# A change to a kernel

A Trainium2 kernel in Tile. Each change is traced through the code before it is run; then its result is given, and at the end why.

## The inputs

From the reference program:

~~~python
D_MODEL = 2048
BATCH = 1
SEQ = 256
DEPTH = 1
CHUNK = 64
PLE_DIM = 256
DN_HEADS = 16
DN_HEAD_DIM = 128
DN_WIDTH = DN_HEADS * DN_HEAD_DIM
SHORT_CONV = 4
CONV_CH = D_MODEL
CONV_KERNEL = 31
N_BRANCHES = 2
EPS = 1e-6
IN_SIZES = (3 * DN_WIDTH,
            DN_WIDTH,
            DN_HEADS,
            DN_HEADS,
            2 * CONV_CH,
            CONV_CH,
            N_BRANCHES * D_MODEL)
IN_COLS = sum(IN_SIZES)
DEPTH_2 = 2
N_MEM = 256
N_A_LAYERS = DEPTH_2 // 2
N_B_LAYERS = DEPTH_2 - N_A_LAYERS
HEAD_DIM = 128
MIX_WIDTH = D_MODEL
MEM_HEADS = 4
MEM_WIDTH = MEM_HEADS * HEAD_DIM
BRANCH_WIDTH = MIX_WIDTH - MEM_WIDTH
POOL_WINDOWS = (2, 4, 8, 16)
N_POOL_GROUPS = len(POOL_WINDOWS)
POOL_GROUP = BRANCH_WIDTH // N_POOL_GROUPS
MOBA_HEADS = BRANCH_WIDTH // HEAD_DIM
MOBA_BLOCK = 256
MOBA_TOPK = 3
Q_CHUNK = 64
IN_WIDTH = 2 * BRANCH_WIDTH + 2 * MEM_WIDTH
DEEPNORM_ALPHA = (2 * DEPTH_2) ** 0.25
DEEPNORM_BETA = (8 * DEPTH_2) ** -0.25
LN_EPS = 1e-5
def setup_inputs(seed=0):
    out = dict(first_inputs(seed))
    for name, value in second_inputs(seed + 1).items():
        if name != "x":
            out[name + "_2"] = value
    return out
def setup_inputs(seed=0):
    import zlib
    import numpy as np
    out = dict(_drawn_inputs(seed))
    spreads = {}
    factors = {'b_gate': 8.0,
     'b_dw': 3.751,
     'ln_g': 2.9,
     'ln_b': 8.0,
     'pool_scale_2': 23.804,
     'g_dn_out': 2.844,
     'mem_2': 3.883,
     'w_mem_kv_2': 3.765}
    for name, (base, spread) in spreads.items():
        noise = np.random.default_rng([zlib.crc32(name.encode()), seed]).standard_normal(out[name].shape)
        drawn = base * np.exp(spread * noise) if base else spread * noise
        out[name] = __import__('jax').numpy.asarray(drawn.astype(out[name].dtype))
    for name, factor in factors.items():
        out[name] = (out[name] * factor).astype(out[name].dtype)
    return out
~~~

## The kernel

This version passes the check below. Parts that the changes do not touch are left out, as marked.

~~~python
import math
from contextlib import ExitStack
import concourse.bass as bass
import concourse.tile as tile
from concourse import mybir
from concourse.masks import make_identity
from concourse._compat import with_exitstack
F32 = mybir.dt.float32
F32R = mybir.dt.float32r
AF = mybir.ActivationFunctionType
OP = mybir.AluOpType
PSUM = bass.MemoryType.PSUM
DRAM = bass.MemoryType.DRAM
D = 2048
T = 256
KT = D // 128
NP = KT // 2
HEADS = 16
ALPHA = 4.0 ** 0.25
HSCALE = 128.0 ** -0.5
NTILES = 57
def R(ap):
    return ap.bitcast(F32R)
class Split:
    def __init__(self, wide=False):
        self.wide = wide
        self.t = [None] * KT
    def at(self, kt, part):
        if self.wide:
            return self.t[kt][:, part]
        return self.t[kt // 2 * 2 + part][:, kt % 2]
    def hi(self, kt):
        return R(self.at(kt, 0))
    def lo(self, kt):
        return R(self.at(kt, 1))
    def both(self, kt):
        return R(self.t[kt]).rearrange("p a b -> p (a b)")
    def pieces(self, p):
        if self.wide:
            return [(self.at(2 * p + i, 0), self.at(2 * p + i, 1), i) for i in range(2)]
        return [(self.t[2 * p], self.t[2 * p + 1], slice(0, 2))]
class Meter:
    def __init__(self, eng, cost):
        self.eng, self.cost, self.used = eng, cost, 0.0
    def __getattr__(self, name):
        f = getattr(self.eng, name)
        def g(*a, **k):
            o = k.get("out", a[0] if a else None)
            n = 1
            for d in o.shape[1:]:
                n *= d
            self.used += self.cost(name, n, a)
            return f(*a, **k)
        return g
def dve_cost(name, n, a):
    return 0.07 + 1.04e-3 * n
def pe_cost(name, n, a):
    if name == "transpose":
        return 0.107
    return max(n / 2400 + 0.0025, 0.06) if a[1].dtype == F32R else max(n / 600, 0.2)
class Unit:
    def __init__(self, src, a, b, need=()):
        self.src, self.a, self.b = src, a, b
        self.parts = [[], [], [], []]
        self.need = need
        self.hook = None
@with_exitstack
def kernel_body(ctx: ExitStack, tc: tile.TileContext, I, out, dbg=None):
    nc = tc.nc
    PE, ACT, DVE = Meter(nc.tensor, pe_cost), nc.scalar, Meter(nc.vector, dve_cost)
    POOL, SP = nc.gpsimd, nc.sync
    cp = ctx.enter_context(tc.tile_pool(name="cp", bufs=1))
    sl = ctx.enter_context(tc.tile_pool(name="sl", bufs=3))
    wk = ctx.enter_context(tc.tile_pool(name="wk", bufs=NTILES))
    sm = ctx.enter_context(tc.tile_pool(name="sm", bufs=4))
    pm = ctx.enter_context(tc.tile_pool(name="pm", bufs=3, space=PSUM))
    px = ctx.enter_context(tc.tile_pool(name="px", bufs=5, space=PSUM))
    dr = ctx.enter_context(tc.tile_pool(name="dr", bufs=2, space=DRAM))
    ctx.enter_context(tc.manual_schedule())
    count = [0]
    def w(n="w"):
        count[0] += 1
        return wk.tile([128, 2, 256], F32, name=f"{n}_{count[0]}", tag="w")
    def small(cols):
        count[0] += 1
        return sm.tile([128, 32], F32, name=f"s_{count[0]}", tag="small", bufs=10)[:, 0:cols]
    def pside(shape):
        count[0] += 1
        n = 1
        for s in shape[1:]:
            n *= s
        t = px.tile([128, 512], F32, name=f"px_{count[0]}", tag="px")[:, 0:n]
        if len(shape) == 3:
            return t.rearrange("p (a b) -> p a b", a=shape[1])
        if len(shape) == 4:
            return t.rearrange("p (a b c) -> p a b c", a=shape[1], b=shape[2])
        return t
    ident = cp.tile([128, 128], F32)
    make_identity(nc, ident)
    triu = cp.tile([128, 128], F32)
    full = w("full")[:, 0, 0:128]
    POOL.memset(full, 1.0)
    POOL.memset(triu, 1.0)
    ones_r = cp.tile([128, 128], F32R)
    ones = ones_r.bitcast(F32)[:, 0:1]
    POOL.affine_select(out=triu, in_=triu, pattern=[[1, 128]], compare_op=OP.is_ge, fill=0.0,
                       base=0, channel_multiplier=-1)
    below = w("below")[:, 0, 0:128]
    POOL.memset(below, 1.0)
    POOL.affine_select(out=below, in_=below, pattern=[[-1, 128]], compare_op=OP.is_gt, fill=0.0,
                       base=0, channel_multiplier=1)
    strict = cp.tile([128, 128], F32R)
    consts = [below, full]
    below = full = None
    pwr = cp.tile([128, 8], F32)
    POOL.memset(pwr[:, 0:4], -0.5)
    POOL.memset(pwr[:, 4:8], 0.5)
    def col(t, c):
        return t[:, c:c + 1]
    side, back = [], []
    ready = set()
    def start(g):
        side.append([g, 0])
    def step(lst, s):
        if s[1] > 0:
            s[1] -= 1
            return
        try:
            k = next(s[0])
            s[1] = (k or 1) - 1
        except StopIteration:
            lst.remove(s)
    def pump():
        DVE.used = max(DVE.used - 0.75 * PE.used, -1.5)
        PE.used = 0.0
        for s in list(side):
            step(side, s)
        for s in list(back):
            step(back, s)
    def wait_for(key):
        while key not in ready:
            yield
    def require(keys):
        for k in keys:
            n = 0
            while k not in ready:
                pump()
                n += 1
                assert n < 5000, k
    units = []
    LOADS, SPLITS = 5, 2
    def load(u):
        count[0] += 1
        u.raw = sl.tile([128, u.a, u.b], F32, name=f"raw_{count[0]}", tag="raw", bufs=4)
        if u is units[0]:
            SP.dma_start(u.raw[:, 0:4], u.src[:, 0:4])
            SP.dma_start(u.raw[:, 4:8], u.src[:, 4:8])
        else:
            SP.dma_start(u.raw, u.src)
    def split_part(u, half, which="hl"):
        if half == 0 and "h" in which:
            count[0] += 1
            u.wh = sl.tile([128, u.a, u.b], F32R, name=f"wh_{count[0]}", tag="wh", bufs=3)
            u.wl = sl.tile([128, u.a, u.b], F32R, name=f"wl_{count[0]}", tag="wl", bufs=3)
        n = u.a * u.b // 2
# ... lines 166 to 205 left out
    def spread(u, fs):
        u.parts = [[] for _ in range(max(4, len(fs) // 3 if len(fs) > 16 else 4))]
        n = -(-len(fs) // len(u.parts))
        for i, f in enumerate(fs):
            u.parts[i // n].append(f)
    def add_halves(box, i, evac):
        t = box["sum"] = box.get("sum") or w("ad")
        ACT.activation(t[:, i], box[i][:, 0], AF.Copy)
        yield
        DVE.tensor_tensor(out=t[:, i], in0=t[:, i], in1=box[i][:, 1], op=OP.add)
        del box[i]
        if not (0 in box or 1 in box):
            yield from evac(t)
    def group(wt, c0, act, evac, key=(), row_major=False, each=None, hook=None, apart=False, wide=True):
        box = {}
        wide = wide and act.wide and not row_major
        for half in range(2):
            need = tuple(key)
            if each:
                need += tuple(f"{each}{p}" for p in range(half * 4, half * 4 + 4))
# ... lines 226 to 229 left out
            if not apart:
                order = [(half, k, i) for k in range(8) for i in range(2)]
                if wide:
                    order.sort(key=lambda x: x[2])
            elif half:
                order = [(1, k, 0) for k in range(8)] + [(h, k, 1) for h in range(2) for k in range(8)]
            else:
                order = [(0, k, 0) for k in range(8)]
            for h, k, i in order:
                def f(u, h=h, k=k, i=i):
# ... lines 240 to 247 left out
                    elif first:
                        count[0] += 1
                        t = pm.tile([128, 2, 256], F32, name=f"pm_{count[0]}", tag="pm")
                        box[i] = box[1] = t
# ... lines 252 to 283 left out
    def split_high(dst, p, src):
        for i in range(2):
            dst.t[2 * p + i] = w("sp")
        for hi, lo, i in dst.pieces(p):
            ACT.activation(R(hi), src[:, i], AF.Copy)
    def split_low(dst, p, src):
        for hi, lo, i in dst.pieces(p):
            DVE.tensor_tensor(out=R(lo), in0=src[:, i], in1=hi, op=OP.subtract)
    def split_act(dst, p, src):
        split_high(dst, p, src)
        split_low(dst, p, src)
    def split_late(dst, p, src, key):
        split_high(dst, p, src)
        yield
        split_low(dst, p, src)
        ready.add(key)
    def bcast_rows(cols, n):
        ps = pside([128, n, 128])
        for i in range(n):
            PE.transpose(ps[:, i, :], cols[:, i:i + 1].to_broadcast([128, 128]), ident)
        return ps
    def add_up(acc, src):
        if acc is not None:
            DVE.tensor_tensor(out=src, in0=acc, in1=src, op=OP.add)
        return src
    def channel_sums(acc):
        ps = pside([128, 2])
        for m in range(2):
            for i in range(2):
                PE.matmul(ps[:, m:m + 1], acc[:, i, m * 128:(m + 1) * 128], ones,
                          start=(i == 0), stop=(i == 1))
        return ps
    def rstd(dst, src, scale, eps):
        n = dst.shape[1]
        DVE.tensor_scalar(dst, src, scale, eps, op0=OP.mult, op1=OP.add)
        POOL.tensor_tensor(out=dst, in0=dst, in1=pwr[:, 0:n], op=OP.pow)
    def kview(ap):
        return ap.rearrange("(k p) c -> p k c", p=128)
    W_IN = kview(I["w_in"][0])
    W_A = kview(I["w_br_a"][0])
    W_B = kview(I["w_br_b"][0])
    W_O = kview(I["w_out"][0])
    W_PG = kview(I["w_ple_gate"][0])
    W_PP = kview(I["w_ple_proj"][0])
    W_IN2 = [kview(I["w_in_2"][i]) for i in range(2)]
    W_O2 = [kview(I["w_out_2"][i]) for i in range(2)]
    W_KV2 = [kview(I["w_mem_kv_2"][i]) for i in range(2)]
    W_KVS = kview(I["w_kv_shared_2"])
    C_ZA, C_BA, C_GA, C_GB, C_ZB, C_G = 6144, 8192, 8224, 10272, 12320, 14368
    V1 = cp.tile([128, 128], F32)
    V2 = cp.tile([128, 77], F32)
    WC = cp.tile([128, 192], F32)
    WD = cp.tile([128, 496], F32)
    G_PRE, B_DW, LN_G, LN_B, G_POST, G_PLE, B_GATE = 0, 16, 32, 48, 64, 80, 96
    LN_G2, LN_B2, POOL_S, G_DN = 0, 32, 64, 76
    def rows(ap):
        return ap.rearrange("(c p) -> c p", p=128)
    def load_vectors1():
        t = w("v1")[:, 0, 0:128]
        r0 = 0
        for ap in (I["b_dw"][0], I["ln_g"][0], I["ln_b"][0], I["g_post"][0],
                   I["g_ple"][0], I["b_gate"][0]):
            n = ap.shape[0] // 128
            SP.dma_start(t[r0:r0 + n, :], rows(ap))
            r0 += n
        return t
    def put_vectors1(t):
        ps = pside([128, 128])
        PE.transpose(ps[:, 16:128], t[0:112], ident[0:112, 0:112])
        DVE.tensor_copy(V1[:, 16:64], ps[:, 16:64])
        DVE.tensor_scalar(V1[:, 64:128], ps[:, 64:128], 0.5, None, op0=OP.mult)
    def vectors2():
        t = w("v2")[:, 0, 0:128]
        r0 = 0
        for ap in (I["ln_g_2"][0], I["ln_g_2"][1], I["ln_b_2"][0], I["ln_b_2"][1],
                   I["pool_scale_2"][0]):
            n = ap.shape[0] // 128
            SP.dma_start(t[r0:r0 + n, :], rows(ap))
            r0 += n
        SP.dma_start(t[r0:r0 + 1, :], rows(I["g_dn_out"][0]))
        wc = w("wc").rearrange("p a b -> p (a b)")
        src = I["w_conv_qkv"][0].rearrange("k (c p) -> (k c) p", p=128)
        for i in range(2):
            SP.dma_start(wc[0:96, i * 128:(i + 1) * 128], src[i * 96:(i + 1) * 96, :])
        wd = w("wd").rearrange("p a b -> p (a b)")
        src = I["w_dw"][0].rearrange("k (c p) -> (k c) p", p=128)
        for i in range(4):
            n = min(128, 496 - i * 128)
            SP.dma_start(wd[0:n, i * 128:(i + 1) * 128], src[i * 128:i * 128 + n, :])
        yield
        yield 6
        ps = pside([128, 512])
        PE.transpose(ps[:, 0:77], t[0:77, :], ident[0:77, 0:77])
        for i in range(2):
            PE.transpose(ps[:, 128 + i * 96:128 + (i + 1) * 96], wc[0:96, i * 128:(i + 1) * 128],
                         ident[0:96, 0:96])
        DVE.tensor_copy(WC, ps[:, 128:320])
        DVE.tensor_copy(V2, ps[:, 0:77])
        DVE.tensor_scalar(V2[:, POOL_S:G_DN], ps[:, POOL_S:G_DN], 0.5, None, op0=OP.mult)
        DVE.tensor_scalar(col(V2, G_DN), ps[:, G_DN:G_DN + 1], -1.0, None, op0=OP.mult)
        ps = pside([128, 512])
        for i in range(4):
            n = min(128, 496 - i * 128)
            PE.transpose(ps[:, i * 128:i * 128 + n], wd[0:n, i * 128:(i + 1) * 128],
                         ident[0:n, 0:n])
        DVE.tensor_scalar(WD, ps[:, 0:496], 0.5, None, op0=OP.mult)
        ready.add("vec2")
    H = Split()
    def norm_in():
        xs, pss = [], {}
        def transposes(p):
            pss[p] = pside([128, 2, 256])
            for i in range(2):
                for m in range(2):
                    PE.transpose(pss[p][:, i, m * 128:(m + 1) * 128],
                                 xs[p][:, m, i * 128:(i + 1) * 128], ident)
        for p in range(NP):
            xs.append(w("x"))
            SP.dma_start(xs[p], token_pairs(I["x"][0], p))
            if p == 0:
                g = w("g")[0:16, 0, 0:128]
                ACT.dma_start(g, rows(I["g_pre"][0]))
        load(units[0])
        load(units[1])
        t1 = load_vectors1()
        ssq = small(16).rearrange("p (m k) -> p m k", m=2)
        for p in range(NP):
            junk = w("jk")
            ACT.activation(junk[:, 0], xs[p][:, 0], AF.Square, accum_out=ssq[:, 0, p:p + 1])
            DVE.scalar_tensor_tensor(junk[:, 1], xs[p][:, 1], 1.0, xs[p][:, 1], op0=OP.mult,
                                     op1=OP.mult, accum_out=ssq[:, 1, p:p + 1])
            if p == 0:
                ps = pside([128, 16])
                PE.transpose(ps, g, ident[0:16, 0:16])
                DVE.tensor_copy(V1[:, 0:16], ps)
            if p < 4:
                transposes(p)
        r = small(2)
        DVE.tensor_reduce(out=r, in_=ssq, op=OP.add, axis=mybir.AxisListType.X)
        rstd(r, r, 1.0 / D, 1e-6)
        ps = bcast_rows(r, 2)
        rb = w("rb")[:, 0]
        ACT.activation(rb, ps.rearrange("p a b -> p (a b)"), AF.Copy)
        for n in range(NP + 1):
            if n in (0, 1, 3, 5):
                split_part(units[n // 3], (n + 1) // 2 % 2, "h")
            if n > 0:
                p = n - 1
                if p < 4:
                    split_low(H, p, xs[p])
                for i in range(2 if p >= 4 else 0):
                    DVE.scalar_tensor_tensor(H.lo(2 * p + i), pss[p][:, i],
                                             col(V1, G_PRE + 2 * p + i), H.at(2 * p + i, 0),
                                             op0=OP.mult, op1=OP.subtract)
                del pss[p]
            for i in range(2 if 4 <= n < NP else 0):
                H.t[2 * n + i] = w("sp")
            for i in range(2 if n < NP else 0):
                c = col(V1, G_PRE + 2 * n + i)
                if n < 4:
                    DVE.scalar_tensor_tensor(xs[n][:, i], pss[n][:, i], c, rb, op0=OP.mult,
                                             op1=OP.mult)
                else:
                    ACT.activation(H.hi(2 * n + i), pss[n][:, i], AF.Copy, scale=c)
            if n < 4:
                split_high(H, n, xs[n])
            if 0 < n < 5:
                for m in range(2):
                    ACT.activation(xs[n + 3][:, m], xs[n + 3][:, m], AF.Copy, scale=r[:, m:m + 1])
            if 1 < n < 6:
                transposes(n + 2)
            if n in (0, 2, 4, 6):
                split_part(units[n // 4], n // 2 % 2, "l")
            if n > 0:
                yield
        put_vectors1(t1)
        ready.add("h7")
    gs = cp.tile([128, 2, HEADS], F32)
    bet = cp.tile([128, 2, HEADS], F32)
    gh = cp.tile([128, 2, HEADS], F32R)
    gl = cp.tile([128, 2, HEADS], F32)
    ekend = cp.tile([128, HEADS], F32)
    egc1 = cp.tile([128, HEADS], F32)
    def decays():
        raw = w("wba").rearrange("p a b -> p (a b)").rearrange("p (k c) -> p k c", c=32)
        SP.dma_start(raw, W_IN[:, :, C_BA:C_BA + 32])
        cst = w("abc").rearrange("p a b -> p (a b)")
        SP.dma_start(cst[:, 0:16], I["a_log"][0:1, :].to_broadcast([128, 16]))
        SP.dma_start(cst[:, 16:32], I["dt_bias"][0:1, :].to_broadcast([128, 16]))
        ACT.activation(ones_r, consts.pop(), AF.Copy)
        ACT.activation(strict, consts.pop(), AF.Copy)
        yield from wait_for("h7")
        wh = w("wbah").rearrange("p a b -> p (a b)").rearrange("p (k c) -> p k c", c=32)
        wl = w("wbal").rearrange("p a b -> p (a b)").rearrange("p (k c) -> p k c", c=32)
        ACT.activation(R(wh), raw, AF.Copy)
        DVE.tensor_tensor(out=R(wl), in0=raw, in1=wh, op=OP.subtract)
        yield 2
        ps = pside([128, 256])
        for kt in range(KT):
            PE.matmul(ps[0:32], R(wh)[:, kt], H.hi(kt), start=(kt == 0), stop=False)
            PE.matmul(ps[0:32], R(wh)[:, kt], H.lo(kt), start=False, stop=False)
            PE.matmul(ps[0:32], R(wl)[:, kt], H.hi(kt), start=False, stop=(kt == KT - 1))
            if kt % 4 == 3:
                yield
        ba = w("ba")[0:32, 0]
        ACT.activation(ba, ps[0:32], AF.Copy)
        yield
        ps = pside([128, 2, 32])
        for m in range(2):
            PE.transpose(ps[:, m], ba[:, m * 128:(m + 1) * 128], ident[0:32, 0:32])
        yield
        q = [cst[:, 64 + 32 * i:96 + 32 * i].rearrange("p (c h) -> p c h", c=2) for i in range(6)]
        ACT.activation(bet, ps[:, :, 0:16], AF.Tanh, scale=0.5)
        DVE.tensor_tensor(out=q[0], in0=ps[:, :, 16:32],
                          in1=cst[:, None, 16:32].to_broadcast([128, 2, 16]), op=OP.add)
        DVE.tensor_scalar(bet, bet, 0.5, 0.5, op0=OP.mult, op1=OP.add)
        DVE.scalar_tensor_tensor(q[1], q[0], -1.0, q[0], op0=OP.mult, op1=OP.max)
        ACT.activation(cst[:, 32:48], cst[:, 0:16], AF.Exp)
        ACT.activation(q[1], q[1], AF.Exp, scale=-1.0)
        yield
        DVE.tensor_scalar(q[2], q[1], 2.0, None, op0=OP.add)
        DVE.reciprocal(q[2], q[2])
        DVE.tensor_tensor(out=q[2], in0=q[1], in1=q[2], op=OP.mult)
        DVE.tensor_tensor(out=q[3], in0=q[2], in1=q[2], op=OP.mult)
        DVE.tensor_scalar(q[4], q[3], 1.0 / 17.0, None, op0=OP.mult)
        for d in (15, 13, 11, 9, 7, 5, 3):
            DVE.scalar_tensor_tensor(q[4], q[4], 1.0 / d, q[3], op0=OP.add, op1=OP.mult)
        DVE.scalar_tensor_tensor(q[4], q[4], 1.0, q[2], op0=OP.add, op1=OP.mult)
        DVE.tensor_scalar(q[0], q[0], 0.0, None, op0=OP.max)
        DVE.scalar_tensor_tensor(q[4], q[4], 2.0, q[0], op0=OP.mult, op1=OP.add)
        DVE.scalar_tensor_tensor(gs, q[4], -1.0,
                                 cst[:, None, 32:48].to_broadcast([128, 2, 16]),
                                 op0=OP.mult, op1=OP.mult)
        yield
        ACT.activation(gh, gs, AF.Copy)
        yield
        DVE.tensor_tensor(out=gl, in0=gs, in1=gh.bitcast(F32), op=OP.subtract)
        yield 3
        ps = pside([128, 2, 16])
        PE.matmul(ps[:, 0], strict.bitcast(F32), gs[:, 0], start=True, stop=True)
        PE.matmul(ps[:, 1], triu, gs[:, 1], start=True, stop=True)
        ACT.activation(ekend, ps[:, 0], AF.Exp)
        ACT.activation(egc1, ps[:, 1], AF.Exp)
        ready.add("gs")
    DT, ER = {}, {}
    def decay_tables(quads, key):
        yield from wait_for("gs")
        for qd in quads:
            mhs, mls = [], []
            for pr in (2 * qd, 2 * qd + 1):
                mh, ml = w("mh"), w("ml")
                mhs.append(mh)
                mls.append(ml)
                for e in range(4):
                    ACT.activation(R(mh[:, e // 2, e % 2 * 128:e % 2 * 128 + 128]), triu, AF.Copy,
                                   scale=gh.bitcast(F32)[:, e % 2, 2 * pr + e // 2:2 * pr + e // 2 + 1])
                g = gl[:, :, 2 * pr:2 * pr + 2].rearrange("p c h -> p h c")
                for c in range(2):
                    DVE.tensor_tensor(out=R(ml[:, :, c * 128:c * 128 + 128]),
                                      in0=triu[:, None, :].to_broadcast([128, 2, 128]),
                                      in1=g[:, :, c:c + 1].to_broadcast([128, 2, 128]), op=OP.mult)
            yield 6
            pss = []
            for i in range(2):
                ps = pside([128, 4, 128])
                PE.matmul(ps, strict, R(mhs[i]), start=True, stop=False)
                PE.matmul(ps, strict, R(mls[i]), start=False, stop=True)
                pss.append(ps)
            pe = pside([128, 4, 128])
            for i in range(2):
                for n, x in enumerate((mhs[i], mls[i])):
                    PE.matmul(pe[:, 2 * i:2 * i + 2], ones_r, R(x)[:, :, 128:256],
                              start=(i == 0 and n == 0), stop=(i == 1 and n == 1),
                              skip_group_check=True)
            er = w("er").rearrange("p a b -> p (a b)").rearrange("p (e j) -> p e j", e=4)
            for i in range(2):
                dt = w("dt").rearrange("p a b -> p (a b)").rearrange("p (e j) -> p e j", e=4)
                ACT.activation(dt, pss[i], AF.Exp)
                POOL.affine_select(out=dt, in_=dt, pattern=[[0, 4], [1, 128]],
                                   compare_op=OP.is_ge, fill=0.0, base=0, channel_multiplier=-1)
                DT[2 * qd + i] = dt
            ACT.activation(er, pe, AF.Exp)
            ER[qd] = er
            yield
        ready.add(key)
    KQ, VT = {}, {}
    def conv4(ps, ct, dsts):
        yield from wait_for("vec2")
        acc = w("acc")
        for i in range(2):
            ACT.activation(acc[:, i], ps[:, i], AF.Copy, scale=col(WC, 3 * 48 + ct + i))
        for s in (1, 2, 3):
            for i in range(2):
                DVE.scalar_tensor_tensor(acc[:, i, s:], ps[:, i, 0:T - s],
                                         col(WC, (3 - s) * 48 + ct + i), acc[:, i, s:],
                                         op0=OP.mult, op1=OP.add)
            yield
        if len(dsts) == 1:
            ACT.activation(dsts[0], acc, AF.Silu)
        else:
            for i in range(2):
                ACT.activation(dsts[i], acc[:, i], AF.Silu)
    def ev_q(pr):
        def f(ps):
            for h in (2 * pr, 2 * pr + 1):
                KQ[h] = w("kq")
            yield from conv4(ps, 2 * pr, [KQ[2 * pr + i][:, 1] for i in range(2)])
        return f
    def ev_k(pr):
        def f(ps):
            yield from conv4(ps, 16 + 2 * pr, [KQ[2 * pr + i][:, 0] for i in range(2)])
        return f
    def ev_v(pr):
        def f(ps):
            VT[pr] = w("vt")
            yield from conv4(ps, 32 + 2 * pr, [VT[pr]])
            start(delta_a(pr))
        return f
    UQ, VR, OA = {}, {}, {}
    hs = cp.tile([128, 8, 16], F32)
    BATCHES = ((0, 1, 2), (3, 4), (5, 6, 7))
    batch_of = {pr: i for i, b in enumerate(BATCHES) for pr in b}
    scr = [dr.tile([16 * len(b), 1024], F32, name=f"scr_{i}", tag=f"scr{i}", bufs=1)
           for i, b in enumerate(BATCHES)]
    scr2 = [dr.tile([2, 16 * len(b), 512], F32, name=f"scr2_{i}", tag=f"scr2{i}", bufs=1)
            for i, b in enumerate(BATCHES)]
    def dn(pr, what):
        o = {"nsu": 0, "sqs": 4, "eq": 8}[what]
        return hs[:, pr, o:o + 4].rearrange("p (h c) -> p h c", h=2)
    def delta_a(pr):
        nsu, sqs, eq = dn(pr, "nsu"), dn(pr, "sqs"), dn(pr, "eq")
        kes = hs[:, pr, 12:14]
        hh = (2 * pr, 2 * pr + 1)
        yield
        t = small(16).rearrange("p (a h c) -> p a h c", a=4, h=2)
        k0 = w("k0")
        for e, h in enumerate(hh):
            pk = pside([128, 2, 2, 128])
            for k in range(2):
                for c in range(2):
                    PE.transpose(pk[:, k, c], KQ[h][:, k, c * 128:(c + 1) * 128], ident)
            yield
            for k in range(2):
                for c in range(2):
                    ACT.activation(k0[:, 1, 0:128], pk[:, k, c], AF.Square,
                                   accum_out=t[:, 2 + k, e, c:c + 1])
            ACT.activation(k0[:, 0, e * 128:(e + 1) * 128], pk[:, 0, 0], AF.Copy)
            yield
        DVE.tensor_scalar(t[:, 0], t[:, 2], 1e-6, None, op0=OP.add)
        DVE.tensor_scalar(eq, t[:, 3], 1.28e-4, 1.28e-10, op0=OP.mult, op1=OP.add)
        DVE.reciprocal(t[:, 1], t[:, 0])
        DVE.scalar_tensor_tensor(nsu, t[:, 1], -1.0,
                                 bet[:, :, 2 * pr:2 * pr + 2].rearrange("p c h -> p h c"),
                                 op0=OP.mult, op1=OP.mult)
        DVE.tensor_tensor(out=kes, in0=nsu[:, :, 0], in1=ekend[:, 2 * pr:2 * pr + 2], op=OP.mult)
        POOL.tensor_tensor(out=hs[:, pr, 4:8], in0=t[:, 0].rearrange("p h c -> p (h c)"),
                           in1=pwr[:, 4:8], op=OP.pow)
        yield from wait_for(f"dt{pr // 2}")
        yield
        for e, h in enumerate(hh):
# ... lines 644 to 667 left out
        for e in range(2):
            for c in range(2):
                PE.transpose(pv[:, 2 * e + c], VT[pr][:, e, c * 128:(c + 1) * 128], ident)
        yield
        VR[pr] = w("vr").rearrange("p a b -> p (a b)").rearrange("p (h c j) -> p h c j", h=2, c=2)
# ... lines 673 to 676 left out
        if pr % 2:
            del ER[pr // 2]
        ready.add(f"da{pr}")
        if pr == BATCHES[batch_of[pr]][-1]:
            start(invert(batch_of[pr]))
    amat = cp.tile([128, 1024], F32)
    POOL.memset(amat, 0.0)
    PB = {}
# ... lines 685 to 718 left out
    def delta_b(pr):
# ... lines 720 to 722 left out
        P = w("P").rearrange("p a b -> p (a b)").rearrange("p (e j) -> p e j", e=4)
# ... lines 724 to 732 left out
        for e in range(4):
            PE.transpose(ps[:, e], P[:, e], ident)
        yield
        PT = w("PT").rearrange("p a b -> p (a b)").rearrange("p (e j) -> p e j", e=4)
# ... lines 737 to 749 left out
        PT = None
# ... lines 751 to 757 left out
        for c in range(2):
# ... lines 759 to 777 left out
            if c == 0:
# ... lines 779 to 792 left out
                yield 2
        ready.add(f"db{pr}")
        P = pt = None
        po = pside([128, 2, 2, 128])
# ... lines 797 to 810 left out
        for e in range(2):
            for c in range(2):
                PE.transpose(ps[:, 2 * e + c], o[:, e, c * 128:(c + 1) * 128], ident)
        yield
        r, sq = small(8), w("sq")
# ... lines 816 to 826 left out
        OA[pr] = o
        ready.add(f"oa{pr}")
    UB = {}
    def ev_glu_b(p):
        def f(ps):
            UB[p] = w("ub")
            ACT.activation(UB[p], ps, AF.Tanh, scale=0.5)
            yield
        return f
    def ev_glu_a(p):
        def f(ps):
            DVE.scalar_tensor_tensor(UB[p], UB[p], 1.0, ps, op0=OP.add, op1=OP.mult)
            ready.add(f"u{p}")
            yield
        return f
# ... lines 842 to 860 left out
    def norm_u():
        yield
        acc = w("su")
        DVE.tensor_tensor(out=acc, in0=UB[0], in1=UB[1], op=OP.add)
        for p in range(2, NP):
            DVE.tensor_tensor(out=acc, in0=acc, in1=UB[p], op=OP.add)
            yield
        yield from layer_norm(UB, 1e-6, put_u, acc, 2)
    def put_u(p, t):
        for i in range(2):
            c = 2 * p + i
            ACT.activation(t[:, i], t[:, i], AF.Silu, scale=col(V1, LN_G + c), bias=col(V1, LN_B + c))
        ready.add(f"ub{p}")
        yield
    def layer_norm(ts, eps, put, acc, pace):
# ... lines 876 to 905 left out
    OG, UG, M, GB = Split(), Split(True), {}, {}
    def ev_z(src, p, key, dst, name):
        def f(ps):
            z = w("z")
            ACT.activation(z, ps, AF.Silu)
            ps = None
            yield from wait_for(key)
            DVE.tensor_tensor(out=z, in0=z, in1=src[p], op=OP.mult)
            del src[p]
            yield
            yield from split_late(dst, p, z, f"{name}{p}")
        return f
    def ev_gate(p, br, dst):
        def f(ps):
            t = w("gt")
            for i in range(2):
                ACT.activation(t[:, i], ps[:, i], AF.Tanh, scale=0.5,
                               bias=col(V1, B_GATE + 16 * br + 2 * p + i))
            dst[p] = t
            yield
        return f
    def ev_ya(p):
        def f(ps):
            DVE.scalar_tensor_tensor(M[p], M[p], 1.0, ps, op0=OP.add, op1=OP.mult)
            yield
        return f
    MX = Split(True)
    def ev_yb(p):
        def f(ps):
            g = GB.pop(p)
            DVE.scalar_tensor_tensor(g, g, 1.0, ps, op0=OP.add, op1=OP.mult)
            DVE.tensor_tensor(out=g, in0=g, in1=M.pop(p), op=OP.add)
            yield
            yield from split_late(MX, p, g, f"m{p}")
        return f
    def token_pairs(src, p):
        return src.rearrange("(m q) c -> q m c", m=2)[:, :, p * 256:(p + 1) * 256]
    def load_pairs(src, p):
        t = w("ld")
        ACT.dma_start(t, token_pairs(src, p))
        return t
    def pair_t(t):
        ps = pside([128, 2, 256])
        for i in range(2):
            for m in range(2):
                PE.transpose(ps[:, i, m * 128:(m + 1) * 128], t[:, m, i * 128:(i + 1) * 128], ident)
        return ps
    XT = {}
    def reload_x(key):
        ld = {}
        for p in range(NP + 2):
# ... lines 957 to 959 left out
            if p >= 2:
# ... lines 961 to 965 left out
                t = None
        ready.add(key)
    def mem_t():
        ld = {}
        for p in range(NP + 2):
            if p < NP:
                ld[p] = load_pairs(I["mem_2"][0], p)
            yield 2
            if p >= 2:
                ps = pair_t(ld.pop(p - 2))
                yield
                split_act(MT, p - 2, ps)
        ready.add("mt")
    st = {}
    TP, X1, X1S, E = {}, {}, Split(True), {}
    def ev_out(p):
        def f(ps):
            sq = w("sq")
            ACT.activation(sq, ps, AF.Square, scale=0.5)
            TP[p] = w("tp")
            for i in range(2):
                ACT.activation(TP[p][:, i], ps[:, i], AF.Copy, scale=col(V1, G_POST + 2 * p + i))
            yield
            st["a"] = add_up(st.get("a"), sq)
            if p == NP - 1:
                start(residual1())
        return f
# ... lines 993 to 1009 left out
    PS = Split()
    def load_p():
        ld = w("p")
        ACT.dma_start(ld, I["p"][0, 0].rearrange("(m q) c -> q m c", m=2))
        yield 3
        ps = pair_t(ld)
        yield
        split_act(PS, 0, ps)
        ready.add("p")
    def ple_units():
        for half in range(2):
            u = Unit(W_PP[:, :, half * 1024:(half + 1) * 1024], 2, 1024, ("p",))
            for q in range(4):
                def f(u, q=q, half=half):
                    p = 4 * half + q
                    count[0] += 1
                    ps = pm.tile([128, 2, 256], F32, name=f"pm_{count[0]}", tag="pm")
                    for k in range(2):
# ... lines 1028 to 1035 left out
                    def ev():
                        E[p] = w("e")
                        ACT.activation(E[p], ps, AF.Copy)
                        yield
# ... lines 1040 to 1044 left out
        def f(ps):
            th = w("th")
            ACT.activation(th, ps, AF.Tanh, scale=0.5)
            ps = None
            DVE.scalar_tensor_tensor(E[p], th, 1.0, E[p], op0=OP.add, op1=OP.mult)
            yield
            ACT.activation(th, E[p], AF.Square, scale=0.5)
            yield
            st["b"] = add_up(st.get("b"), th)
            if p == NP - 1:
                start(residual2())
# ... lines 1056 to 1073 left out
    MT = Split(True)
    MK, MV = [{}, {}], [{}, {}]
    def ev_copy(dst, key, name):
        def f(ps):
            t = w(name)
            ACT.activation(t, ps, AF.Copy)
            dst[key] = t
            ready.add(f"{name}{key}")
            yield
        return f
    def mem_groups(i, which):
        for g in which:
            if g < 2:
                group(W_KV2[i], g * 256, MT, ev_copy(MK[i], g, f"mk{i}_"), ("mt",))
            else:
                group(W_KV2[i], g * 256, MT, ev_copy(MV[i], g - 2, f"mv{i}_"), ("mt",),
                      row_major=True)
    def attend(q, k, v, causal, dst):
# ... lines 1092 to 1132 left out
        for e in range(2):
            pt = pside([128, 4, 128])
            for n, (kk, m) in enumerate(blocks):
                PE.transpose(pt[:, n], prs[e][:, m, kk * 128:(kk + 1) * 128], ident)
            pss[e] = pt
        yield
# ... lines 1139 to 1155 left out
    MQ, MO = [{}, {}], [{}, {}]
    def mem_attention(i):
        for g in range(2):
            yield from wait_for(f"mk{i}_{g}")
            yield from wait_for(f"mv{i}_{g}")
            yield from wait_for(f"mq{i}_{g}")
            MO[i][g] = w("mo")
            yield 3
            yield from attend(MQ[i][g], MK[i][g], MV[i][g], None, MO[i][g])
            del MQ[i][g], MK[i][g], MV[i][g]
            ready.add(f"mo{i}_{g}")
    rc = cp.tile([128, 16], F32)
    for i in range(16):
        POOL.memset(rc[:, i:i + 1], 1.0 / (i + 1))
    BR, PL = Split(), {}
# ... lines 1171 to 1191 left out
    def pool_units():
        for g in range(4):
# ... lines 1194 to 1196 left out
            for j in range(3):
                def f(u, j=j, g=g):
                    count[0] += 1
                    ps = pm.tile([128, 2, 256], F32, name=f"pm_{count[0]}", tag="pm")[:, 0]
                    for k in range(3):
# ... lines 1202 to 1206 left out
                    def ev():
                        c = 3 * g + j
                        if c % 2 == 0 or c // 2 not in PL:
                            PL[c // 2] = w("pl")
                        ACT.activation(PL[c // 2][:, c % 2], ps, AF.Copy, scale=col(V2, POOL_S + c))
                        if c % 2:
                            ready.add(f"pl{c // 2}")
                        yield
                    side.insert(0, [ev(), 0])
                u.parts[j].append(f)
            units.append(u)
    X3 = [Split(True), Split()]
    def ev_swish(src, sp, key, i, p):
        def f(ps):
            th = w("th")
            ACT.activation(th, ps, AF.Tanh, scale=0.5)
            yield
            DVE.scalar_tensor_tensor(th, th, 1.0, ps, op0=OP.add, op1=OP.mult)
            ps = None
            yield from wait_for(key)
            DVE.tensor_tensor(out=th, in0=th, in1=src[sp], op=OP.mult)
            del src[sp]
            yield
            yield from split_late(X3[i], p, th, f"x3{i}_{p}")
# ... lines 1231 to 1251 left out
    def norm1():
        yield from layer_norm(T1, 1e-5, put_h1, st.pop("c"), 1)
    def put_h1(p, t):
        for i in range(2):
            c = 2 * p + i
            ACT.activation(t[:, i], t[:, i], AF.Identity, scale=col(V2, LN_G2 + c),
                           bias=col(V2, LN_B2 + c))
        yield from split_late(H1, p, t, f"h1_{p}")
    KK, VV, AT = {}, {}, {}
    def ev_q2(g):
        def f(ps):
            q = w("q2")
            ACT.activation(q, ps, AF.Copy)
            start(heads2(g, q))
            yield
        return f
    def causal_mask():
        t = w("cm")[:, 0]
        POOL.memset(t, 0.0)
        POOL.affine_select(out=t[:, 128:256], in_=t[:, 128:256], pattern=[[-1, 128]],
                           compare_op=OP.is_ge, fill=-1e30, base=0, channel_multiplier=1)
        return t
    def heads2(g, q):
        yield from wait_for(f"kk{g}")
        yield from wait_for(f"vv{g}")
        if g:
            yield from wait_for(f"at{g - 1}")
        AT[g] = w("at")
        if g == 0:
            st["cm"] = causal_mask()
        yield from attend(q, KK[g], VV[g], st["cm"], AT[g])
        del KK[g], VV[g]
        ready.add(f"at{g}")
    bn = cp.tile([128, 2, NP, 6], F32)
    fin = cp.tile([128, 2, 16], F32)
    sel = cp.tile([5, 2], F32)
    OG2, GBC, GB5 = {}, {}, {}
    def last_vectors():
# ... lines 1290 to 1304 left out
        for j in range(4):
# ... lines 1306 to 1312 left out
            GB5[j] = lo
        ready.add("lastv")
    def resid2():
        yield 4
        for p in range(NP):
            ps = pside([128, 2, 256])
            for m in range(2):
                for i in range(2):
                    PE.transpose(ps[:, m, i * 128:(i + 1) * 128], T1[p][:, i, m * 128:(m + 1) * 128],
                                 ident)
            yield
            ACT.activation(T1[p], ps, AF.Copy, scale=ALPHA)
            yield
            ready.add(f"rs{p}")
    def ev_last(p):
        def f(ps, only=None):
            yield from wait_for(f"rs{p}")
            for m in range(2) if only is None else (only,):
                j = p // 2
                if p % 2 == 0:
                    OG2[m, j] = w("og").rearrange("p a b -> p (a b)")
                t = OG2[m, j][:, (p % 2) * 256:(p % 2 + 1) * 256]
                DVE.tensor_tensor(out=t, in0=T1[p][:, m], in1=ps[:, m], op=OP.add)
                DVE.bn_stats(bn[:, m, p], t)
                if p == NP - 1:
                    yield from finish(m)
                else:
                    yield from wait_for("lastv")
                    DVE.tensor_tensor(out=t, in0=t, in1=GBC[j][:, (p % 2) * 256:(p % 2 + 1) * 256],
                                      op=OP.mult)
        return f
    LH = {}
    def moments(m):
        mv, r = fin[:, m, 0:2], fin[:, m, 2:3]
        DVE.bn_aggr(mv, bn[:, m].rearrange("p a b -> p (a b)"))
        rstd(r, mv[:, 1:2], 1.0, 1e-5)
        t = OG2[m, 3][:, 256:512]
        DVE.tensor_tensor(out=t, in0=t, in1=GBC[3][:, 256:512], op=OP.mult)
    def shift_cols(m):
        mv, r, nm, row = fin[:, m, 0:2], fin[:, m, 2:3], fin[:, m, 3:4], fin[:, m, 8:13]
        DVE.scalar_tensor_tensor(nm, mv[:, 0:1], -1.0, r, op0=OP.mult, op1=OP.mult)
        DVE.tensor_copy(R(row[:, 0:2]), nm.to_broadcast([128, 2]))
        DVE.tensor_tensor(out=R(row[:, 2:3]), in0=nm, in1=row[:, 0:1], op=OP.subtract)
    def shift_rows(m):
        ps = pside([128, 128])
        PE.transpose(ps[0:5], fin[:, m, 8:13], ident)
        LH[m] = w("lh")[0:5, 0, 0:128]
        ACT.activation(R(LH[m]), ps[0:5], AF.Copy)
    def put_out(m, j):
        pc = pside([128, 512])
        PE.matmul(pc, R(LH[m]), R(GB5[j]), start=True, stop=True)
        DVE.scalar_tensor_tensor(OG2[m, j], OG2[m, j], fin[:, m, 2:3], pc, op0=OP.mult, op1=OP.add)
        q = ACT if m and j % 2 else SP
        q.dma_start(out[0, m * 128:(m + 1) * 128, j * 512:(j + 1) * 512], OG2[m, j])
    def finish(m):
        moments(m)
        if m == 0:
            shift_cols(0)
            yield 3
            shift_rows(0)
            ready.add("fin0")
        else:
            yield from wait_for("fin0")
            put_out(0, 0)
            shift_cols(1)
            put_out(0, 1)
            shift_rows(1)
            put_out(0, 2)
            put_out(0, 3)
            for j in range(4):
                put_out(1, j)
            ready.add("fin1")
    warm = small(1)
    ACT.activation(warm, triu[:, 0:1], AF.Square)
    start(decay_tables([0, 1], "dt0"))
    def also(a, b):
        yield from wait_for(a)
        ready.add(b)
    start(also("dt0", "dt1"))
    for qd in (2, 3):
        def later(qd=qd):
            yield from wait_for(f"da{2 * qd - 2}")
            yield from decay_tables([qd], f"dt{qd}")
        start(later())
    def glu(p):
        group(W_IN, C_GB + 256 * p, H, ev_glu_b(p))
        group(W_IN, C_GA + 256 * p, H, ev_glu_a(p))
    back.append([conv31(), 0])
    for pr in range(8):
        group(W_IN, 256 * pr, H, ev_q(pr))
        group(W_IN, 2048 + 256 * pr, H, ev_k(pr))
        group(W_IN, 4096 + 256 * pr, H, ev_v(pr))
        if pr < 5:
            glu(pr)
    for p in range(5, NP):
        glu(p)
    for p in range(NP):
        group(W_IN, C_G + 256 * p, H, ev_gate(p, 0, M))
    for p in range(NP):
        group(W_IN, C_ZA + 256 * p, H, ev_z(OA, p, f"oa{p}", OG, "og"))
    for p in range(NP):
        group(W_A, 256 * p, OG, ev_ya(p), each="og")
    for p in range(NP):
        group(W_IN, C_G + 2048 + 256 * p, H, ev_gate(p, 1, GB))
    for p in range(NP):
        group(W_IN, C_ZB + 256 * p, H, ev_z(UB, p, f"ub{p}", UG, "ug"))
    for p in range(NP):
        group(W_B, 256 * p, UG, ev_yb(p), each="ug", wide=0 < p < NP - 1)
    def prepare1():
        start(reload_x("xt"))
        start(load_p())
        start(mem_t())
    for p in range(NP):
        group(W_O, 256 * p, MX, ev_out(p), each="m", hook=prepare1 if p == 0 else None,
              wide=p < NP - 1)
    ple_units()
    mem_groups(0, [0])
    for p in range(NP):
        group(W_PG, 256 * p, X1S, ev_ple(p), each="x1_" if p == 0 else None,
              wide=0 < p < NP - 1)
    mem_groups(0, [1, 2, 3])
    for p in range(6):
        group(W_IN2[0], 256 * p, X2S, ev_branch(p), each="x2_" if p == 0 else None, wide=p > 0,
              hook=(lambda: start(mem_attention(0))) if p == 0 else None)
    for g in range(2):
        group(W_IN2[0], 3072 + 256 * g, X2S, ev_copy(MQ[0], g, "mq0_"))
    pool_units()
    for p in range(6):
        group(W_IN2[0], 1536 + 256 * p, X2S, ev_swish(PL, p, f"pl{p}", 0, p))
    for g in range(2):
        group(W_IN2[0], 3584 + 256 * g, X2S, ev_swish(MO[0], g, f"mo0_{g}", 0, 6 + g))
    for p in range(NP):
        group(W_O2[0], 256 * p, X3[0], ev_res(p), each="x30_", wide=p < NP - 1)
    mem_groups(1, [0, 1, 2, 3])
    for g in range(6):
        group(W_KVS, 256 * g, H1, ev_copy(KK, g, "kk"), each="h1_" if g == 0 else None, wide=g > 0,
              hook=(lambda: start(mem_attention(1))) if g == 0 else None)
    for g in range(6):
        group(W_KVS, 1536 + 256 * g, H1, ev_copy(VV, g, "vv"), row_major=True)
    for g in range(6):
        group(W_IN2[1], 256 * g, H1, ev_q2(g))
    for g in range(2):
        group(W_IN2[1], 3072 + 256 * g, H1, ev_copy(MQ[1], g, "mq1_"))
    for p in range(6):
        group(W_IN2[1], 1536 + 256 * p, H1, ev_swish(AT, p, f"at{p}", 1, p))
    for g in range(2):
        group(W_IN2[1], 3584 + 256 * g, H1, ev_swish(MO[1], g, f"mo1_{g}", 1, 6 + g))
    for p in range(NP):
        group(W_O2[1], 256 * p, X3[1], ev_last(p), row_major=True, each="x31_", apart=p == NP - 1,
              hook=(lambda: (start(resid2()), start(last_vectors()))) if p == 0 else None)
    run_units(norm_in())
    require(["fin0", "fin1"])
_INS = ['x', 'p', 'g_pre', 'w_in', 'b_gate', 'w_conv_qkv', 'a_log', 'dt_bias', 'g_dn_out', 'w_dw',
        'b_dw', 'ln_g', 'ln_b', 'w_br_a', 'w_br_b', 'w_out', 'g_post', 'w_ple_gate', 'w_ple_proj',
        'g_ple', 'mem_2', 'w_in_2', 'w_out_2', 'w_mem_kv_2', 'ln_g_2', 'ln_b_2', 'pool_w_2',
        'pool_scale_2', 'w_kv_shared_2']
_OUTS = [((1, 256, 2048), 'float32')]
def kernel(**inputs):
    import numpy as _np
    import concourse.bacc as _bacc
    import concourse.tile as _tile
    from concourse import mybir as _mybir
    from concourse.bass_utils import run_bass_kernel_spmd as _run
    nc = _bacc.Bacc("TRN2", target_bir_lowering=False, num_devices=1)
    arrays, ins, outs = {}, {}, []
    for name in _INS:
        a = _np.ascontiguousarray(inputs[name])
        arrays[f"in_{name}_dram"] = a
        ins[name] = nc.dram_tensor(f"in_{name}_dram", a.shape, _mybir.dt.from_np(a.dtype),
                                   kind="ExternalInput").ap()
    for i, (shape, dtype) in enumerate(_OUTS):
        dt = _mybir.dt.from_np(_np.dtype(dtype))
        outs.append(nc.dram_tensor(f"out_{i}_dram", shape, dt, kind="ExternalOutput").ap())
    with _tile.TileContext(nc) as tc:
        kernel_body(tc, ins, outs[0])
    r = _run(nc, [arrays], core_ids=[0])
    return r.results[0]["out_0_dram"]
~~~

## The check

Each version is built for the chip and then run in the instruction-level simulator with its race detector on. The run must end, and the outputs must be finite and agree with the reference within bounds. A version can fail by a data race, a semaphore race, a deadlock, NaN or inf, wrong values, a read of memory that it has not written, or a refusal by the build. The simulator fills memory that was never written with NaN and refuses most reads of bytes that still belong to an earlier tile. Tile gives a tile its slot at its first write; tiles of one tag take their slots in the order in which the code first writes them, while other ready work may be reordered; a deadlock over slots is found when the kernel is built. The race detector takes semaphore waits and drains, with what follows from them, as order. Queue order serves between TensorE's matmuls and transposes, except in the row-tile case below; on another engine it does not order a compute instruction's write after an earlier compute instruction's read, whatever the distance. It also counts as data races, when nothing orders them, two engines on one PSUM bank and 32-partition quadrant, reads included; two matmuls from different row tiles of one tiling mode into one bank and quadrant; and two Pool instructions in which different Q7 cores both read or both write the same 16 partitions, the cores being counted from each operand's start partition. A wait on an engine's compute instruction covers its earlier compute instructions. Most reads of SBUF or PSUM bytes last written under another tensor's name are refused, padding included.

## Change 1, to the kernel above

~~~diff
--- before.py
+++ after.py
@@ -397,6 +397,11 @@
                 for m in range(2):
                     PE.transpose(pss[p][:, i, m * 128:(m + 1) * 128],
                                  xs[p][:, m, i * 128:(i + 1) * 128], ident)
+        def keep_warm(n):
+            for _ in range(n):
+                PE.matmul(junk_ps, ident, ident, start=True, stop=True)
+        junk_ps = pside([128, 128])
+        keep_warm(14)
         for p in range(NP):
             xs.append(w("x"))
             SP.dma_start(xs[p], token_pairs(I["x"][0], p))
@@ -418,10 +423,13 @@
                 DVE.tensor_copy(V1[:, 0:16], ps)
             if p < 4:
                 transposes(p)
+        keep_warm(6)
         r = small(2)
         DVE.tensor_reduce(out=r, in_=ssq, op=OP.add, axis=mybir.AxisListType.X)
         rstd(r, r, 1.0 / D, 1e-6)
         ps = bcast_rows(r, 2)
+        keep_warm(10)
+        junk_ps = None
         rb = w("rb")[:, 0]
         ACT.activation(rb, ps.rearrange("p a b -> p (a b)"), AF.Copy)
         for n in range(NP + 1):
~~~

### Trace

1. The diff, hunk by hunk.
- Hunk 1: adds `keep_warm(n)`, n fp32 matmuls `PE.matmul(junk_ps, ident, ident, start=True, stop=True)`; adds `junk_ps = pside([128, 128])`, one more tile of tag "px" (pool `px`, `bufs=5`, one bank each); issues 14 matmuls before the x loads.
- Hunk 2: `keep_warm(6)` after the square loop; `keep_warm(10)` after `bcast_rows(r, 2)`; then `junk_ps = None`. The junk tile lives from the start of `norm_in` until the last of these ten matmuls.

2. Operand legality. Both inputs are `ident`, an F32 SBUF tile of 128×128 that `make_identity(nc, ident)` writes at the top of the body. The output is fp32, 128 columns, 512 bytes of one bank. Plain fp32 matmuls are legal, and `pe_cost` reads `a[1].dtype`, which the positional call supplies. Nothing reads `junk_ps`, so there is no cross-engine bank conflict on it.

3. Neighbours on TensorE. All junk matmuls are full-array writes with `start=True` to a bank of their own tile. The Trainium skill, "PSUM — Partial Sum Buffer", states that matmuls start and complete in program order and that `first_mm` clears bits only in the bank holding the output. No other accumulation group is disturbed, and queue order covers the repeated writes.

4. The closure. `keep_warm` reads `junk_ps` at call time. The last call comes before `junk_ps = None`, so every call sees the tile. `PE.used` grows, which only shifts the value `pump` gives `DVE.used`; its use for pacing lies in lines left out.

5. Slots of tag "px" in the passing code, in order of first write:
- p = 0: `ps = pside([128, 16])` for g, read at once by `DVE.tensor_copy(V1[:, 0:16], ps)` and then released.
- p = 0..3: `pss[0]`, `pss[1]`, `pss[2]`, `pss[3]` from `transposes(p)`.
- p = 4..7: `if p < 4` is false, no new tile.
- `bcast_rows(r, 2)`: one tile.
The first reader of `pss[n]` for n < 4 is `DVE.scalar_tensor_tensor(xs[n][:, i], pss[n][:, i], c, rb, ...)`, which needs `rb`. `rb` is written by `ACT.activation(rb, ps.rearrange(...), AF.Copy)` from the broadcast tile. So four `pss` tiles are held until the broadcast tile has been written and read: 4 + 1 = 5, exactly `bufs=5`.

6. The same count after the change. Junk takes slot A at `keep_warm(14)`. The g tile takes B and frees it after the copy. `pss[0..3]` take four slots, B included. Live at `bcast_rows`: junk and `pss[0..3]`, five of five. The broadcast tile is a sixth.

7. Question: can any of the five be released before the broadcast tile's first write?
- `pss[0..3]` wait on `rb`, which waits on the broadcast tile. None can free.
- Junk is released only after all its accessors, including the ten matmuls of `keep_warm(10)`, which the code writes after the transposes of `bcast_rows`. These ten depend on data only through `ident` and the earlier junk writes, not on `r` or the broadcast tile. If they run ahead of the broadcast transposes, junk frees slot A and the broadcast tile takes it.

8. Question: may they run ahead? Under Tile's ordinary scheduling first writes of a tag are held in code order; junk's first write is already past, and other ready work may be reordered. That would close the cycle harmlessly. But the body enters `ctx.enter_context(tc.manual_schedule())` before any instruction. The kernel's generators, `pump`, `step` and `Meter` interleave the instruction streams by hand, which is consistent with program order being kept per engine. With program order kept, the TensorE queue holds the broadcast transpose waiting for a slot, with the ten junk matmuls behind it. The cycle is: broadcast transpose needs junk's release, the release needs matmul 30, and matmul 30 stands behind the transpose.

9. Other users of "px" in this window. No `yield` occurs in `norm_in` before `if n > 0: yield`, so no side generator allocates in between. `run_units` is left out. Any tile it held could only tighten the count.

10. After `rb`. If step 8's cycle were broken, junk is gone by n = 0, and `transposes(n + 2)` for n = 2..5 and `put_vectors1` see the passing code's slot count. No output value depends on junk.

11. Weighing. Operands, banks and values are clean. The one fault is the sixth live tile against five slots. It becomes a deadlock if TensorE order is the written order, which `tc.manual_schedule()` points to, and such a slot cycle is found at build. The escape is reordering of the last ten matmuls ahead of `bcast_rows`, which would give a pass. The forecast is a deadlock over the "px" slots at the broadcast transpose.

Verdict before the run: it deadlocks (chance of passing: 17 in 100).

### Result

The version deadlocked.

~~~text
DeadlockException: Deadlock detected!
Tile px_32_239 (needed by I-240, InstMatmult from kernel.py::53) is waiting for a slot of tag 'px' of pool 'px' (bufs=5); all of that tag's slots are held by px_20_188, px_22_196, px_24_204, px_26_212, px_4_136.
If the tiles on a line above must be live at the same time, raise bufs= for their tag or give some of them another tag.
  line 1494, in kernel: with _tile.TileContext(nc) as tc:
~~~

## Trying a fix

Steps 6 to 8 found this fault. `px_32_239` is the `bcast_rows(r, 2)` tile, `px_4_136` is `junk_ps`, and the other four holders are `pss[0..3]`: six against `bufs=5`. The warming tile needs a slot outside "px"; `pm` has three, unused here by the printed `norm_in` lines.

~~~diff
--- before.py
+++ after.py
@@ -401,5 +401,5 @@
             for _ in range(n):
                 PE.matmul(junk_ps, ident, ident, start=True, stop=True)
-        junk_ps = pside([128, 128])
+        junk_ps = pm.tile([128, 2, 256], F32, name="pm_warm", tag="pm")[:, 0, 0:128]
         keep_warm(14)
         for p in range(NP):
~~~

The "px" count returns to five, and PSUM stays at 3 + 5 = 8 banks. The warming tile takes one of three "pm" slots and is dropped before the first yield of `norm_in`, so a later group only follows earlier matmuls in its bank. The remaining risk is the metered `PE.used`, about 6.4 from 30 matmuls, which may shift `pump` pacing and the tight `w` slots. `run_units` is not printed. Chance of passing: 88 in 100.

The patched version passed the check.

The run confirms that moving the warming tile to "pm" cures the fault for the check and that the pacing risk did not show; the patched version was not run on a chip. All 30 warm-up matmuls stay in place, and what is given up is one of three "pm" slots until `junk_ps = None`. Setting `keep_warm(10)` and the `None` line before `bcast_rows(r, 2)` is another place to mend, untested.

## Why change 1 failed

The rule is Tile's: a tile gets its slot at its first write, and the slot frees only after the last access of the tile that held it. Here the last accesses of `junk_ps` are written after the broadcast transposes that need its slot, and the deadlock shows that they were not moved ahead, likely because of `tc.manual_schedule()`. Before the change, the broadcast tile took the fifth slot, so `rb` could be written and the `pss` tiles freed.

On a chip. The build stops while the instructions are being ordered, so no program exists and nothing reaches a chip.

The trace in hindsight. Steps 5 to 7 decided it and hold. Step 8 rested on a guess about `tc.manual_schedule()`, whose behaviour is not printed; the result settles that the last ten matmuls were not ordered ahead of the broadcast transposes. Steps 4 and 9 touched on left-out lines such as `run_units`; the five holders in the message match junk and `pss[0..3]`, so no tile from those lines held a slot, and the patched version passed with the pacing of `PE.used` still changed.

To carry over. When a change adds a tile to a pool tag, even a scratch target that nothing reads, count the tag's live tiles at each first write between the new tile's first and last access, against `bufs`. If the last access is written after an allocation that needs the slot, check whether the schedule can move it ahead.
